# A change to a kernel

A Trainium2 kernel in raw Bass. Each change is traced through the code before it is run; then its result is given, and at the end why.

## The inputs

From the reference program:

~~~python
D_MODEL = 2048
BATCH = 1
SEQ = 256
DEPTH = 1
DEC_BATCH = 8
DEC_SEQ = 4
PAST_LEN = 1024
PAGE_SIZE = 128
A_HEADS = 8
A_DQK = 128
A_DV = 256
A_QK_W = A_HEADS * A_DQK
A_V_W = A_HEADS * A_DV
A_CHUNK = 64
GATE_CAP = 15.0
B_HEADS = 16
B_Q_LORA = 512
B_KV_LORA = 512
B_NOPE = 128
B_ROPE = 64
B_QK = B_NOPE + B_ROPE
B_V = 128
ROPE_THETA = 10000.0
Q_BLOCK = 128
ATTN_SCALE = B_QK ** -0.5
D_FF = 5632
CONV_W = 3
EPS = 1e-6
IN_SPLITS = (A_QK_W, A_QK_W, A_V_W, A_V_W, A_HEADS, A_HEADS, B_Q_LORA, B_KV_LORA, B_ROPE, D_MODEL, D_MODEL)
D_IN = sum(IN_SPLITS)
kernel_name = 'hybrid_mlstm_mla_convffn_step'
~~~

The reference program's inputs, by name, type and shape:

~~~text
x_prompt: float32 [1, 256, 2048]
x_sample: float32 [8, 4, 2048]
cache_kv_latent: float32 [1, 80, 128, 512]
cache_k_rope: float32 [1, 80, 128, 64]
state_mlstm_C: float32 [1, 8, 8, 128, 256]
state_mlstm_n: float32 [1, 8, 8, 128]
state_mlstm_m: float32 [1, 8, 8]
state_conv: float32 [1, 8, 2, 11264]
page_table: int32 [8, 8]
g_attn_norm: float32 [1, 2048]
w_in: float32 [1, 2048, 11344]
b_gates: float32 [1, 16]
g_q_a: float32 [1, 512]
w_uq: float32 [1, 512, 16, 192]
g_qk_nope_q: float32 [1, 128]
g_qk_rope_q: float32 [1, 32]
g_kv_a: float32 [1, 512]
w_uk: float32 [1, 512, 16, 128]
w_uv: float32 [1, 512, 16, 128]
g_qk_nope_k: float32 [1, 128]
g_qk_rope_k: float32 [1, 32]
g_mlstm_out: float32 [1, 2048]
w_branch_a: float32 [1, 2048, 2048]
w_branch_b: float32 [1, 2048, 2048]
w_out: float32 [1, 2048, 2048]
g_ffn_norm: float32 [1, 2048]
w_up: float32 [1, 2048, 11264]
w_conv: float32 [1, 3, 11264]
b_conv: float32 [1, 11264]
w_down: float32 [1, 5632, 2048]
~~~

## The kernel

This version passes the check below. Parts that the changes do not touch are left out, as marked.

~~~python
from contextlib import ExitStack
import math
import numpy as np
import concourse.bass as bass
from concourse import mybir
F32 = mybir.dt.float32
F32R = mybir.dt.float32r
I32 = mybir.dt.int32
ALU = mybir.AluOpType
ACT = mybir.ActivationFunctionType
AX = mybir.AxisListType
P = 128
D = 2048
KC = D // P
S_P, NB, S_S = 256, 8, 4
N_S = NB * S_S
T = S_P + N_S
# ... lines 18 to 21 left out
AH, DQK, DV = 8, 128, 256
BH, QL, KVL, NOPE, ROPE, BV = 16, 512, 512, 128, 64, 128
# ... lines 24 to 33 left out
O_I, O_CQ, O_CKV, O_KR, O_GA, O_GB = 6144, 6160, 6672, 7184, 7248, 9296
GRP = FC // 2
KD = GRP // 2
class At:
    def __init__(self, c, step=0, i=None):
        self.c, self.step, self.i = c, step, i
    def __add__(self, k):
        return At(self.c + k, self.step, self.i)
    def __sub__(self, k):
        return self + (-k)
    def of(self, mul=1, add=0):
        if self.i is None:
            return self.c * mul + add
        return self.i * (self.step * mul) + (self.c * mul + add)
    def div(self, n, add=0, mul=1):
        if self.i is None:
            return (self.c // n + add) * mul
        return self.i * (self.step // n * mul) + (self.c // n + add) * mul
    def mod(self, n):
        return self.c % n
def need(eng, sem, value):
    if isinstance(value, int) and value < 1:
        return
    eng.wait_ge(sem, value)
class Own:
    def __init__(self, sem):
        self.sem, self.count = sem, At(0)
    def step(self, eng, ins):
# ... lines 62 to 70 left out
def constants():
    parts, at, n = [], {}, 0
# ... lines 73 to 78 left out
        at[name] = (n, a.shape[0], a.shape[1])
# ... lines 80 to 115 left out
    first = (at, parts)
    parts, at, n = [], {}, 0
# ... lines 118 to 120 left out
    frm, to = row[:, None], row[None, :]
# ... lines 122 to 124 left out
def build(nc, A, O):
    ctx = ExitStack()
    def sb(stack, name, shape, dt=F32):
        return stack.enter_context(nc.sbuf_tensor(name, shape, dt))
    def lasting(name):
        return ctx.enter_context(nc.semaphore(name))
    phase_sems = []
    def sem(name):
        phase_sems.append(nc.alloc_semaphore(name=name))
        return phase_sems[-1]
# ... lines 135 to 146 left out
    with ctx:
        bank = [ctx.enter_context(nc.psum_tensor(f"bank{i}", [P, 512], F32)) for i in range(8)]
# ... lines 149 to 153 left out
        xnH = sb(ctx, "xnH", [P, KC, T], F32R)
        xnL = sb(ctx, "xnL", [P, KC, T], F32R)
# ... lines 156 to 158 left out
        def arena(name, shape, at, dt=F32):
# ... lines 160 to 180 left out
        def store(eng, dst, src, add=1):
# ... lines 182 to 186 left out
        w_in_v = A["w_in"][0].rearrange("(k p) n -> p k n", p=P)
        wa_v = A["w_branch_a"][0].rearrange("(k p) n -> p k n", p=P)
        wb_v = A["w_branch_b"][0].rearrange("(k p) n -> p k n", p=P)
# ... lines 190 to 195 left out
        w_done = lasting("w_done")
        z_free = [lasting(f"z_free{s}") for s in range(4)]
        def w_load(sp, n, view, col, width=P, k0=0, kc=KC):
            need(sp, w_lo, n.of(1, -3))
            slot = stage[:, n.mod(4), :].rearrange("p (k m) -> p k m", m=P)
            src = view[:, k0:k0 + kc, bass.ds(col, width)]
            sp.dma_start(slot[:, 0:kc, 0:width], src).then_inc(w_landed[n.mod(4)], 16)
        def split_hi(act, n, width=P, kc=KC):
            need(act, w_landed[n.mod(4)], n.div(4, 1, 16))
            need(act, w_done, n.of(1, -1))
            a = stage[:, n.mod(4), :].rearrange("p (k m) -> p k m", m=P)[:, 0:kc, 0:width]
            h = ws["hi"][:, n.mod(2), :].rearrange("p (k m) -> p k m", m=P)[:, 0:kc, 0:width]
            act.activation(h, a, ACT.Copy).then_inc(w_hi, 1)
        def split_lo(dve, n, width=P, kc=KC):
            need(dve, w_hi, n.of(1, 1))
            a = stage[:, n.mod(4), :].rearrange("p (k m) -> p k m", m=P)[:, 0:kc, 0:width]
            h = ws["hi"][:, n.mod(2), :].rearrange("p (k m) -> p k m", m=P)[:, 0:kc, 0:width]
            lo = ws["lo"][:, n.mod(2), :].rearrange("p (k m) -> p k m", m=P)[:, 0:kc, 0:width]
            dve.tensor_tensor(lo, a, h.bitcast(F32), ALU.subtract).then_inc(w_lo, 1)
        def block(pe, n, z, xH, xL, width=P, kc=KC, first=True, last=True, ready=None):
            need(pe, w_hi, n.of(1, 1))
            if first:
                need(pe, z_free[z.mod(4)], z.div(4))
            out = bank[z.mod(4)][0:width, 0:T]
            for k in range(kc):
                if ready is not None:
                    ready(k)
                hi = ws["hi"][:, n.mod(2), k * P:k * P + width]
                pe.matmul(out, hi, xH(k), start=first and k == 0, stop=False)
                pe.matmul(out, hi, xL(k), start=False, stop=False)
            need(pe, w_lo, n.of(1, 1))
            for k in range(kc):
                lo = ws["lo"][:, n.mod(2), k * P:k * P + width]
                mm = pe.matmul(out, lo, xH(k), start=False, stop=last and k == kc - 1)
            mm.then_inc(w_done, 1)
        ws = {"hi": w_hi_t, "lo": w_lo_t}
        N0 = 9
# ... lines 233 to 254 left out
        class Norm:
# ... lines 256 to 261 left out
            def add(self, pe, c):
# ... lines 263 to 281 left out
            def vector(self, dve):
# ... lines 283 to 285 left out
                for c in range(self.n):
                    if self.H is not None:
                        if c >= 2:
                            dve.wait_ge(nm["lo"], self.lo0() + c - 1)
                        dst = self.buf["y"][:, c % 2, :]
                    else:
                        dst = self.src[:, c, :]
# ... lines 293 to 300 left out
            def low(self, dve, c):
                dve.wait_ge(nm["hi"], self.h0 + c + 1)
                dve.tensor_tensor(self.L[:, c, :], self.buf["y"][:, c % 2, :], self.H[:, c, :].bitcast(F32), ALU.subtract).then_inc(nm["lo"], 1)
# ... lines 304 to 311 left out
        GW = 2 * BQK
        QCH, KCH, VCH = 0, BH // 2, BH // 2 + 4
# ... lines 314 to 316 left out
        with ExitStack() as heads:
# ... lines 318 to 397 left out
            with nc.Block() as blk:
                @blk.sync
                def _(sp):
# ... lines 401 to 435 left out
                    def chunk(i):
                        if i < 4:
                            sp.wait_ge(w_lo, N0 + i - 3)
                        else:
                            read(i - 4)
                        view, c0, width = ((uq_v, i * GW, GW) if i < KCH else (uk_v, (i - KCH) * 512, 512) if i < VCH else
                                           (uv_v, (i - VCH) * 512, 512))
                        sp.dma_start(chunk_of(i, width), view[:, :, c0:c0 + width]).then_inc(c_land[slot_of(i)], 16)
# ... lines 444 to 477 left out
                def _(pe):
# ... lines 479 to 550 left out
                    def squares(p):
# ... lines 552 to 557 left out
                        for a in range(2):
                            h = 2 * p + a
                            g, j = h % 4, h // 4
                            at = slice(a * ROPE, (a + 1) * ROPE)
# ... lines 562 to 625 left out
                    for h in range(BH + 3):
# ... lines 627 to 631 left out
                        if h == 1:
# ... lines 633 to 639 left out
                            for a in range(2):
                                at = slice(a * ROPE, (a + 1) * ROPE)
# ... lines 642 to 692 left out
                    def scores(p):
# ... lines 694 to 702 left out
                        for t, (c0, c1) in enumerate(((0, P), (P, 3 * P))):
# ... lines 704 to 706 left out
                            for a in range(2):
                                h = 2 * p + a
                                at = slice(a * ROPE, (a + 1) * ROPE)
# ... lines 710 to 729 left out
                    def step(p):
# ... lines 731 to 751 left out
                def _(act):
# ... lines 753 to 765 left out
                    def high(c):
                        act.wait_ge(x_y, c + 1)
                        act.activation(xnH[:, c, :], y[:, c % 2, :], ACT.Copy).then_inc(x_H, 1)
# ... lines 769 to 783 left out
                    def small(m):
# ... lines 785 to 789 left out
                        dst = cqT if m < 4 else ckvT
# ... lines 791 to 927 left out
                def _(pool):
                    for p in range(PAIRS):
                        for a in range(2):
                            h = 2 * p + a
                            pool.wait_ge(q_sq, h + 1)
                            pool.tensor_copy(smp[:, h, :], sqq[:, h % 4, S_P:]).then_inc(q_smp, 1)
                        pool.wait_ge(q_rsq, p + 1)
                        pool.tensor_copy(sqrS[:, p, :], sqr[:, p % 2, S_P:]).then_inc(q_smp, 1)
                    pool.wait_ge(c_done, PAIRS)
                    for h in range(BH):
                        pool.wait_ge(k_sq, h + 1)
                        pool.tensor_copy(sqkS[:, h, :], sqk[:, h % 4, S_P:]).then_inc(k_smp, 1)
                @blk.vector
                def _(dve):
# ... lines 942 to 956 left out
                    def low(c):
                        dve.wait_ge(x_H, c + 1)
                        dve.tensor_tensor(xnL[:, c, :], y[:, c % 2, :], xnH[:, c, :].bitcast(F32), ALU.subtract).then_inc(x_L, 1)
# ... lines 960 to 1103 left out
        with ExitStack() as ph:
# ... lines 1105 to 1172 left out
            with nc.Block() as blk:
                @blk.sync
                def _(sp):
                    def load(b, j):
                        v = sp.value_load(page[0:1, bass.ds(b.of(NPG, j), 1)], min_val=0, max_val=NPOOL - 1)
                        dst = latf[:, b.mod(2), j]
                        need(sp, f_o, b.of(NJ, j + 1 - 2 * NJ))
                        sp.dma_start(dst[:, 0:KVL], lat_v[bass.ds(v, 1)].rearrange("o p c -> (o p) c")).then_inc(f_in[b.mod(2)][j // HALF], 16)
                        sp.dma_start(dst[:, KVL:], kr_v[bass.ds(v, 1)].rearrange("o p c -> (o p) c")).then_inc(f_in[b.mod(2)][j // HALF], 16)
# ... lines 1182 to 1218 left out
                def _(pe):
# ... lines 1220 to 1227 left out
                    def keys(b, j):
                        a = j % 2
                        pe.wait_ge(f_lo, b.of(NPG, j + 1))
                        for g in range(4):
# ... lines 1232 to 1235 left out
                            for k in range(LC):
                                h, lo = latH[:, a, k * P:(k + 1) * P], latL[:, a, k * P:(k + 1) * P]
# ... lines 1238 to 1241 left out
                    def scores(b, j):
# ... lines 1243 to 1249 left out
                        for k in range(LC):
                            h, lo = latH[:, a, k * P:(k + 1) * P], latL[:, a, k * P:(k + 1) * P]
# ... lines 1252 to 1374 left out
                def _(act):
                    def hi(b, j):
                        act.wait_ge(f_t, b.of(NPG, j + 1))
                        need(act, f_s, b.of(NPG, j - 1))
                        act.activation(sqr[:, j % 2, :], latf[:, b.mod(2), j, KVL:], ACT.Square, accum_out=ssr[:, b.mod(2), j:j + 1])
                        act.activation(latH[:, j % 2, :], bank[4][:], ACT.Copy).then_inc(f_hi, 1)
                        act.activation(rT[:, j % 2, :], bank[7][0:ROPE, 0:P], ACT.Copy).then_inc(f_rt, 1)
# ... lines 1382 to 1442 left out
                def _(dve):
# ... lines 1444 to 1446 left out
                    def lo(b, j):
                        dve.wait_ge(f_hi, b.of(NPG, j + 1))
                        dve.tensor_tensor(latL[:, j % 2, :], bank[4][:], latH[:, j % 2, :].bitcast(F32), ALU.subtract).then_inc(f_lo, 1)
# ... lines 1450 to 1489 left out
                    def total(b):
                        a = b.mod(2)
                        dve.wait_ge(f_ex, b.of(2, 2))
                        dve.tensor_reduce(psums[:, a, :], sc[:, a, 0:NPG, :].rearrange("p j q -> p q j"), AX.X, ALU.add).then_inc(f_p8, 1)
                        dve.wait_ge(f_p8, b.of(1, 1))
                        dve.tensor_tensor(psums[0:N_S, a, :], psums[0:N_S, a, :], sc[0:N_S, a, NPG, :], ALU.add).then_inc(f_ps, 1)
                    def inverse(b, at=6):
                        dve.wait_ge(f_sum, b.of(1, 1))
                        dve.reciprocal(rs[:, b.mod(2):b.mod(2) + 1], bank[at][:, 0:1]).then_inc(f_rs, 1)
                    def out(b):
# ... lines 1500 to 1503 left out
                        dve.tensor_scalar(ol[:], bank[6][:], rs[:, a:a + 1], None, ALU.mult).then_inc(f_ol, 1)
# ... lines 1505 to 1534 left out
                    def gates(j):
                        b6 = bank[6]
                        if j == 0:
                            dve.wait_ge(g_in, 16 * 6)
                            dve.tensor_tensor(g3[:], gate_tok[:], gb[:].unsqueeze(1).broadcast_to([P, 3, 2 * AH]), ALU.add).then_inc(g_cp, 1)
# ... lines 1540 to 1549 left out
                        if j == 2:
# ... lines 1551 to 1554 left out
                            for i in range(2):
                                src, dst = run_s[:, i % 2], run_s[:, 1 - i % 2]
                                dve.tensor_tensor(dst[:, :, 2:], src[:, :, 2:], src[:, :, 1 - i:5 - i], ALU.max)
                                for s in range(4 * i, 4 * i + 4):
                                    src, dst = run[:, s % 2], run[:, 1 - s % 2]
# ... lines 1560 to 1568 left out
                        if j == 4:
# ... lines 1570 to 1579 left out
                            dve.tensor_tensor(dif[0:N_S, 7, :], m0s[:], M[0:N_S, 1, 2, :], ALU.subtract).then_inc(g_cp, 1)
                        if j == 6:
# ... lines 1582 to 1584 left out
                            dve.tensor_tensor(decm[:], dif[0:N_S, 7, :].unsqueeze(1).broadcast_to([N_S, NB, AH]),
                                              C("first_of_b").unsqueeze(2).broadcast_to([N_S, NB, AH]), ALU.mult).then_inc(g_a, 1)
# ... lines 1587 to 1598 left out
                    for g in range(4):
                        if g == 2:
                            lo(At(0), 0)
                        dve.wait_ge(uk_hi, g + 1)
                        dve.tensor_tensor(ukL[:, :, g * GC:(g + 1) * GC], uk_stage(g),
                                          ukH[:, :, g * GC:(g + 1) * GC].bitcast(F32), ALU.subtract).then_inc(uk_lo, 1)
                    dve.wait_ge(f_sn, 1)
                    dve.tensor_tensor(scn[:], bank[5][0:N_S, :].rearrange("p (b h s) -> p b h s", b=NB, h=BH),
                                      rk_new[0:N_S].unsqueeze(1).unsqueeze(3).broadcast_to([N_S, NB, BH, S_S]), ALU.mult).then_inc(f_sn1, 1)
                    dve.wait_ge(f_sn1, 1)
                    dve.tensor_tensor(scn[:], scn[:], new_seen.unsqueeze(2).broadcast_to([N_S, NB, BH, S_S]), ALU.add).then_inc(f_scn, 1)
                    middle, end = batches(batch)
                    with dve.Fori(1, NB // 2 - 1) as i:
# ... lines 1612 to 1617 left out
                    out(At(NB - 1))
                    out_turned(At(NB - 1))
                    dve.wait_ge(f_uv, 2)
                    dve.tensor_copy(ol[:, 0:2 * P], bank[0][:, 0:2 * P]).then_inc(f_hq, 1)
# ... lines 1622 to 1633 stand in the diff
            so = sb(ph, "so", [P, 2, T])
            kw = sb(ph, "kw", [P, 3, DQK])
            vt = sb(ph, "vt", [P, 3, DVE_ + 1])
            W = sb(ph, "W", [P, 416])
            sc_ = sb(ph, "sc_m", [P, 4 * P])
            nmr = sb(ph, "nmr", [AH, T])
            qm = sb(ph, "qm", [P, NB, N_S])
# ... lines 1641 to 1652 left out
            H = {x: sem("h_" + x) for x in names}
            c_in = [sem("c_in0"), sem("c_in1")]
            c_out = [sem("c_out0"), sem("c_out1")]
            cp_out = [sem("cp_out0"), sem("cp_out1")]
            seen_t, seen_t_s = C("seen_t"), C("seen_t_s")
            LAST = AH - 1
# ... lines 1659 to 1664 stand in the diff
                with eng.Fori(1, AH // 2 - 1) as i:
                    for s in range(2):
# ... lines 1667 to 1678 stand in the diff
                        sp.dma_start(Cs[:, a, :, 0:DV], A["state_mlstm_C"][0][:, bass.ds(h.of(), 1)].rearrange("b o d v -> d (b o) v")).then_inc(c_in[a], 16)
                        head_load(sp, h, 4)
# ... lines 1681 to 1687 stand in the diff
                    sp.wait_ge(H["fin"], 1)
                    store(sp, O["mlstm_n_p"][0, 0], n_tr[0:AH, :])
                    store(sp, O["mlstm_n_s"][0].rearrange("b h d -> (b h) d"), n_tr[AH:, :])
                    all_stored(sp)
                @blk.tensor
                def _(pe):
                    def step(h, j):
                        a = h.mod(2)
                        if j == 0:
                            read_out(pe, h, 2)
                            need(pe, H["csu"], h.of(NB))
                            for t in range(3):
                                tr = pe.transpose(bank[4][:, t * P:(t + 1) * P], kT_[:, a, t * P:(t + 1) * P], ident)
                            tr.then_inc(H["t"], 1)
                            for t in range(3):
                                tr = pe.transpose(bank[5][:, t * P:(t + 1) * P], vT_[:, 0, t * P:(t + 1) * P], ident)
                            tr.then_inc(H["t"], 1)
                        if j == 1:
                            pe.wait_ge(H["kw"], h.of(3, 3))
                            read_out(pe, h, 3)
                            for t in range(3):
                                tr = pe.transpose(bank[4][:, t * P:(t + 1) * P], vT_[:, 1, t * P:(t + 1) * P], ident)
                            tr.then_inc(H["t"], 1)
                            pe.wait_ge(H["vc0"], h.of(1, 1))
                            pe.matmul(bank[5][:, 0:S_P], kT_[:, a, 0:P], qT_[:, a, 0:S_P], start=True, stop=True)
                            pe.matmul(bank[5][:, S_P:3 * P], kT_[:, a, P:S_P], qT_[:, a, P:S_P], start=True, stop=True)
                            pe.matmul(bank[5][0:N_S, 3 * P:3 * P + N_S], kT_[:, a, S_P:T], qT_[:, a, S_P:], start=True, stop=True)
# ... lines 1715 to 1717 left out
                        if j == 2:
# ... lines 1719 to 1721 left out
                            pe.wait_ge(c_in[a], h.div(2, 1, 16))
# ... lines 1723 to 1742 left out
                        if j >= 4:
# ... lines 1744 to 1748 left out
                            else:
                                pe.wait_ge(H["csu"], h.of(NB, 4))
                            for g in range(4):
                                at = slice(g * N_S, (g + 1) * N_S)
# ... lines 1753 to 1762 stand in the diff
                    pe.wait_ge(H["ncp"], AH)
                    pe.wait_ge(H["nall"], AH)
                    pe.transpose(bank[4][0:AH + NB * AH, 0:P], n_all[:], ident).then_inc(H["t"], 1)
                @blk.scalar
                def _(act):
                    def evac(h, n, j):
                        a = h.mod(2)
                        z = bank[n.mod(4)][:, 0:T]
                        act.wait_ge(w_done, n.of(1, 1))
                        if j == 0:
                            need(act, H["num"], h.of(1, -1))
                            need(act, H["qm"], h.of(1, -1))
                            ins = act.activation(qT_[:, a, :], z, ACT.Copy)
                        elif j == 1:
                            act.activation(kT_[:, a, 0:S_P], z[:, 0:S_P], ACT.Copy, scale=DQK ** -0.5)
                            ins = act.activation(kT_[:, a, S_P:].rearrange("p (g s) -> p g s", g=4), z[:, S_P:].unsqueeze(1).broadcast_to([P, 4, N_S]),
                                                 ACT.Copy, scale=DQK ** -0.5)
                        elif j < 4:
                            need(act, H["t"], h.of(3))
                            act.activation(vT_[:, j - 2, 0:S_P], z[:, 0:S_P], ACT.Copy)
                            ins = act.activation(vT_[:, j - 2, S_P:].rearrange("p (g s) -> p g s", g=4), z[:, S_P:].unsqueeze(1).broadcast_to([P, 4, N_S]), ACT.Copy)
                        else:
                            need(act, H["y"], h.of(2))
                            ins = act.activation(so[:, j - 4, :], z, ACT.Sigmoid)
                        ins.then_inc(z_free[n.mod(4)], 1)
# ... lines 1788 to 1790 left out
                    def step(h, j):
# ... lines 1792 to 1814 left out
                        if j == 3:
                            for c in range(2):
                                act.wait_ge(H["y"], h.of(2, c + 1))
                                act.activation(haH[:, bass.ds(h.of(2, c), 1), :].rearrange("p o t -> p (o t)"), yh[:, c, :], ACT.Copy).then_inc(H["H"], 1)
                            act.wait_ge(H["cp"], h.of(1, 1))
                            act.wait_ge(cp_out[a], h.div(2, 1, 16))
                            act.activation(Cp[:, a, :], bank[6][:, 0:DVE_], ACT.Copy).then_inc(H["cpe"], 1)
                            act.wait_ge(H["cpe"], h.of(1, 1))
                            act.dma_start(O["mlstm_C_p"][0, 0, bass.ds(h.of(), 1)].rearrange("o d v -> (o d) v"), Cp[:, a, 0:DV]).then_inc(cp_out[a], 16)
                            act.activation(n_all[:, bass.ds(h.of(), 1)], Cp[:, a, DV:], ACT.Copy).then_inc(H["nall"], 1)
                        if j == 5:
# ... lines 1826 to 1836 stand in the diff
                        act.wait_ge(c_out[a], 8 * AH)
                        act.wait_ge(cp_out[a], 8 * AH + 16)
                @blk.gpsimd
                def _(pool):
                    def step(h, j):
                        if j == 0:
                            a = h.mod(2)
                            read_out(pool, h, 0)
                            need(pool, H["num"], h.of())
                            pool.tensor_tensor(qm[:], qT_[:, a, S_P:].unsqueeze(1).broadcast_to([P, NB, N_S]),
                                               C("cols_of_b").rearrange("p (b s) -> p b s", b=NB), ALU.mult).then_inc(H["qm"], 1)
                            pool.wait_ge(H["kw"], h.of(3, 3))
                            need(pool, H["cs"], h.of(2))
                            pool.tensor_tensor(km[:], kw[:, 2, :].unsqueeze(1).broadcast_to([P, 2, DQK]),
                                               C("row_of").unsqueeze(2).broadcast_to([P, 2, DQK]), ALU.mult).then_inc(H["km"], 1)
                    def heads_(h, n, blocks, chain):
                        if chain:
                            step(h - 1, 0)
                    head_pairs(pool, heads_)
                @blk.vector
                def _(dve):
                    def step(h, j):
                        a = h.mod(2)
                        col = bass.ds(h.of(), 1)
                        if j == 0:
# ... lines 1862 to 1864 left out
                            for t in range(3):
                                dve.tensor_scalar(kw[:, t, :], bank[4][:, t * P:(t + 1) * P], gwk[:, t, col], None, ALU.mult).then_inc(H["kw"], 1)
                            dve.wait_ge(c_in[a], h.div(2, 1, 16))
                            dve.tensor_copy(Cs[:, a, :, DV:].rearrange("p b o -> p (b o)"), nT[:, :, col].rearrange("p b o -> p (b o)")).then_inc(H["nc"], 1)
                        if j == 1:
                            dve.wait_ge(H["nm"], h.of(1, 1))
                            nm_ = bank[6]
                            dve.scalar_tensor_tensor(W[:, 0:S_P], nm_[:, 0:S_P], ga[:, 0, col], seen_t, ALU.add, ALU.min).then_inc(H["w"], 1)
                            dve.scalar_tensor_tensor(W[:, S_P:3 * P], nm_[:, P:S_P], ga[:, 1, col], seen_t[:, 0:P], ALU.add, ALU.min).then_inc(H["w"], 1)
                            dve.scalar_tensor_tensor(W[0:N_S, 3 * P:], nm_[0:N_S, S_P:T], ga[0:N_S, 2, col], seen_t_s, ALU.add, ALU.min).then_inc(H["w"], 1)
                            dve.wait_ge(H["ex"], h.of(2, 2))
                            dve.tensor_tensor(sc_[:, 0:3 * P], bank[5][:, 0:3 * P], W[:, 0:3 * P], ALU.mult).then_inc(H["sc"], 1)
                            dve.tensor_tensor(sc_[0:N_S, 3 * P:].rearrange("p (g s) -> p g s", g=4),
                                              bank[5][0:N_S, 3 * P:3 * P + N_S].unsqueeze(1).broadcast_to([N_S, 4, N_S]),
                                              W[0:N_S, 3 * P:].unsqueeze(1).broadcast_to([N_S, 4, N_S]), ALU.mult).then_inc(H["sc"], 1)
                        if j == 2:
                            dve.wait_ge(H["ds"], h.of(1, 1))
                            dve.tensor_tensor(ns[:], bank[7][:, 0:DVE_], dws[:], ALU.add).then_inc(H["dn"], 1)
                            dve.wait_ge(H["dn"], h.of(7, 1))
                            srcs = (bank[4], bank[6], ns)
                            for t in range(3):
                                dve.tensor_scalar(dn[:, t:t + 1], srcs[t][:, DV:DVE_], -1.0, gem[:, t, col], ALU.mult, ALU.max).then_inc(H["dn"], 1)
# ... lines 1887 to 1892 left out
                            for t in range(3):
                                dve.tensor_scalar(hn[:, t, :], srcs[t][:, 0:DV], dn[:, t:t + 1], None, ALU.mult).then_inc(H["hn"], 1)
# ... lines 1895 to 1897 left out
                            for t in range(3):
                                dve.tensor_scalar(hn[:, t, :], hn[:, t, :], ssm[:, t:t + 1], None, ALU.mult).then_inc(H["hs"], 1)
                        if j == 3:
                            for c in range(2):
# ... lines 1902 to 1904 left out
                                dve.scalar_tensor_tensor(yh[:, c, :], bank[4 + c][:, 0:T], vec[:, bass.ds(h.of(2, G_ML + c), 1)], so[:, c, :],
                                                         ALU.mult, ALU.mult).then_inc(H["y"], 1)
                            for c in range(2):
                                dve.wait_ge(H["H"], h.of(2, c + 1))
                                at = bass.ds(h.of(2, c), 1)
                                dve.tensor_tensor(haL[:, at, :].rearrange("p o t -> p (o t)"), yh[:, c, :],
                                                  haH[:, at, :].rearrange("p o t -> p (o t)").bitcast(F32), ALU.subtract).then_inc(H["L"], 1)
                        if j >= 4:
                            dve.wait_ge(H["cs"], h.of(2, j - 3))
                            for g in range(4):
                                b = 4 * (j - 4) + g
                                c_ = Cs[:, a, b, :]
                                dve.scalar_tensor_tensor(c_, c_, decb[:, b, col], bank[4 + g][:, 0:DVE_], ALU.mult, ALU.add).then_inc(H["csu"], 1)
                        if j == 5:
                            dve.wait_ge(H["csu"], h.of(NB, NB))
# ... lines 1920 to 1929 stand in the diff
                    dve.memset(ssm[:], 1.0).then_inc(H["one"], 1)
                    dve.wait_ge(H["one"], 3)
                    for a in range(2):
                        dve.memset(Cp[:, a, :], 0.0).then_inc(cp_out[a], 16)
                    head_pairs(dve, heads_)
                    dve.wait_ge(H["t"], 3 * AH + 1)
# ... lines 1936 to 1946 stand in the diff
            w_load(sp, c + (N_O + m), wo_v, c.of(P, m * P))
        def chunk_loop(eng, body, n, per):
# ... lines 1949 to 2039 stand in the diff
        CR = 2 * NB + CW + 1
        QF = 2 * FC // 8
        EXT = 2 + S_P + NB * (2 + S_S)
        CE = EXT - 2
        NX = GRP - KC
        PER_G = 2 * GRP + 2 * KC
        cv = sb(ctx, "cv", [P, 2 * FC, CR + 2])
        axH = sb(ctx, "axH", [P, NX, T], F32R)
        axL = sb(ctx, "axL", [P, NX, T], F32R)
        rin = nc.alloc_sbuf_tensor_at("rin", [CR, 2, QF * P], F32, offset=nc.sbuf_base - 8 * NX * T)
        xb = sb(ctx, "xb", [P, 2, T])
        e = sb(ctx, "e", [P, 2, 2, EXT])
        cc = sb(ctx, "cc", [P, 2, 2, EXT])
        sqs = nc.alloc_sbuf_tensor_at("sqs", [P, 3, T], F32, offset=nc.sbuf_base - 16 * EXT)
        acc = sqs[:, 2, :]
        sg = sb(ctx, "sg_f", [P, 2, CE])
        a32 = sb(ctx, "a32", [P, 2, T])
        rb = sb(ctx, "rb_f", [P, T])
        cvo, yb, yl = out_rows[:, 0:18 * P].rearrange("p (r m) -> p r m", m=P), out_rows[:, 18 * P:24 * P], out_rows[:, 24 * P:30 * P]
        yb, yl = (b.rearrange("p (t m) -> p t m", t=3) for b in (yb, yl))
        rin_in, r_t, r_ev = [sem("rin_in0"), sem("rin_in1")], sem("r_t"), sem("r_ev")
        xb_in = [sem("xb_in0"), sem("xb_in1")]
        n_H, n_L, n_sq, n_acc, n_sum, n_rt, n_r = (sem("fn_" + x) for x in ("H", "L", "sq", "acc", "sum", "rt", "r"))
        (u_zero, u_prev, u_new, u_id, u_cv, u_sg, u_g, u_a, u_H, u_L) = (
            sem("u_" + x) for x in ("zero", "prev", "new", "id", "cv", "sg", "g", "a", "H", "L"))
        c_t, c_ev, c_out, y_t, y_ev, y_out, y_last, y_mid = (sem(x) for x in ("cv_t", "cv_ev", "cv_out", "y_t", "y_ev", "y_out", "y_last", "y_mid"))
# ... lines 2066 to 2069 left out
        def up_at(g, j, m):
            return At(N_U + PER_G * g + 2 * j.c + m, 2 * j.step, j.i)
        def down_at(g, c, m):
            return At(N_U + PER_G * g + 2 * GRP + 2 * c.c + m, 2 * c.step, c.i)
        def up_count(g, j, m):
            return At(2 * GRP * g + 2 * j.c + m, 2 * j.step, j.i)
        def conv_row(g, j, m):
            return j.of(1, g * GRP + m // 2 + m % 2 * FC)
        def up_load(sp, g, j, m):
            w_load(sp, up_at(g, j, m), up_v, j.of(P, (g * GRP + m // 2) * P + m % 2 * FF))
        def down_load(sp, g, c, m):
            w_load(sp, down_at(g, c, m), down_v, c.of(P, m // 2 * P), k0=g * GRP + m % 2 * KD, kc=KD)
# ... lines 2082 to 2100 left out
        with nc.Block() as blk:
            @blk.sync
            def _(sp):
# ... lines 2104 to 2111 left out
                for c in range(KC):
# ... lines 2113 to 2116 left out
                    if c >= 2:
                        n = At(N_O + c - 2)
                        sp.wait_ge(z_free[n.mod(4)], n.div(4, 1))
# ... lines 2120 to 2147 left out
            def _(pe):
# ... lines 2149 to 2160 left out
                def first_block(n):
# ... lines 2162 to 2164 left out
                    for k in range(KC):
                        pe.wait_ge(n_L, k + 1)
                        hi = ws["hi"][:, n.mod(2), k * P:(k + 1) * P]
# ... lines 2168 to 2173 left out
                    for k in range(KC):
                        lo = ws["lo"][:, n.mod(2), k * P:(k + 1) * P]
# ... lines 2176 to 2234 left out
            def _(act):
# ... lines 2236 to 2239 left out
                def high(c):
                    n = At(N_O + c)
                    act.wait_ge(z_free[n.mod(4)], n.div(4, 1))
                    act.activation(xnH[:, c, :], hT[:, c, :], ACT.Copy, scale=vec[:, G_FFN + c:G_FFN + c + 1]).then_inc(n_H, 1)
                    need(act, n_acc, c - 1)
                    act.activation(sqs[:, c % 2, :], hT[:, c, :], ACT.Square).then_inc(n_sq, 1)
# ... lines 2246 to 2315 left out
            def _(pool):
# ... lines 2317 to 2350 left out
            def _(dve):
# ... lines 2352 to 2356 left out
                def low(c):
                    dve.wait_ge(n_H, c + 1)
                    dve.scalar_tensor_tensor(xnL[:, c, :], hT[:, c, :], vec[:, G_FFN + c:G_FFN + c + 1], xnH[:, c, :].bitcast(F32),
                                             ALU.mult, ALU.subtract).then_inc(n_L, 1)
# ... lines 2361 to 2373 left out
                for g in range(2):
                    def up(j, beyond=False):
                        for m in range(4):
# ... lines 2377 to 2393 left out
                            if m % 2:
                                k = At(GRP * g + j.c + a, j.step, j.i)
                                gate, val = cc[:, 0, a, :], cc[:, 1, a, :]
# ... lines 2397 to 2406 left out
                    def down(c):
                        for m in range(4):
# ... lines 2409 to 2411 left out
                            h_ = chunk(hT, c + m // 2)
# ... lines 2413 to 2429 left out
def kernel(**inputs):
# ... lines 2431 to 2434 left out
    for name, value in inputs.items():
        a = np.ascontiguousarray(value)
        arrays[f"in_{name}_dram"] = a
        ins[name] = nc.dram_tensor(f"in_{name}_dram", a.shape, mybir.dt.from_np(a.dtype), kind="ExternalInput").ap()
# ... lines 2439 to 2443 left out
~~~

## The check

Each version is built for the chip and then run in the instruction-level simulator with its race detector on. The run must end, and the outputs must be finite and agree with the reference within bounds. A version can fail by a data race, a semaphore race, a deadlock, NaN or inf, wrong values, a read of memory that it has not written, or a refusal by the build. The simulator fills memory that was never written with NaN and refuses most reads of bytes that still belong to an earlier tile.

## Change 1, to the kernel above

~~~diff
--- before.py
+++ after.py
@@ -1622,12 +1622,16 @@
                     split_lo(dve, At(N0))
         kept.close()
         recycle()
-        def branch_load(sp, c, m, n0, view, gate):
-            w_load(sp, At(n0 + 2 * c.c + m, 2 * c.step, c.i), w_in_v if m % 2 else view, c.of(P, m // 2 * P + (gate if m % 2 else 0)))
+        N_A = N0 + 6 * AH
+        GATES = 8
+        def a_load(sp, i):
+            c, gate = (i, True) if i < GATES else (i - GATES, False) if i < 2 * GATES else (i // 2, i % 2 == 1)
+            w_load(sp, At(N_A + i), w_in_v if gate else wa_v, c * P + (O_GA if gate else 0))
         haH = sb(ctx, "haH", [P, KC, T], F32R)
         haL = sb(ctx, "haL", [P, KC, T], F32R)
         DVE_ = DV + 1
         with ExitStack() as ph:
+            early = sb(ph, "early_gates", [P, GATES, T])
             qT_ = sb(ph, "qT_m", [P, 2, T])
             kT_ = sb(ph, "kT_m", [P, 2, 3 * P])
             vT_ = sb(ph, "vT_m", [P, 2, 3 * P])
@@ -1659,6 +1663,8 @@
             def read_out(eng, h, j):
                 n = At(N0 + 6 * h.c + j, 6 * h.step, h.i)
                 eng.wait_ge(z_free[n.mod(4)], n.div(4, 1))
+            def steps(h):
+                return GATES if h.i is None and h.c == AH else 6
             def head_pairs(eng, body):
                 body(At(0), At(N0), True, False)
                 body(At(1), At(N0 + 6), True, True)
@@ -1667,12 +1673,14 @@
                         body(At(s, 2, i), At(N0 + 6 * s, 12, i), True, True)
                 body(At(LAST - 1), At(N0 + 6 * (LAST - 1)), True, True)
                 body(At(LAST), At(N0 + 6 * LAST), True, True)
-                body(At(AH), None, False, True)
+                body(At(AH), At(N_A), True, True)
             with nc.Block() as blk:
                 @blk.sync
                 def _(sp):
                     def heads_(h, n, blocks, chain):
-                        if not blocks:
+                        if h.i is None and h.c == AH:
+                            for m in range(4, GATES + 4):
+                                a_load(sp, m)
                             return
                         a = h.mod(2)
                         need(sp, c_out[a], h.div(2, 0, 16))
@@ -1681,7 +1689,7 @@
                         head_load(sp, h, 5)
                         for m in range(4):
                             if n.i is None and h.c == LAST:
-                                branch_load(sp, At(0), m, N0 + 6 * AH, wa_v, O_GA)
+                                a_load(sp, m)
                             else:
                                 head_load(sp, h + 1, m)
                     head_pairs(sp, heads_)
@@ -1753,10 +1761,10 @@
                                 mm = pe.matmul(bank[4 + g][:, 0:DVE_], km[at, i, :], vt[at, 2, 0:DVE_], start=True, stop=True)
                             mm.then_inc(H["cs"], 1)
                     def heads_(h, n, blocks, chain):
-                        for j in range(6):
+                        for j in range(steps(h)):
                             if blocks:
                                 block(pe, n + j, n + j, lambda k: xnH[:, k, :], lambda k: xnL[:, k, :])
-                            if chain:
+                            if chain and j < 6:
                                 step(h - 1, j)
                     pe.wait_ge(xn_back, 32)
                     head_pairs(pe, heads_)
@@ -1826,11 +1834,15 @@
                             act.wait_ge(H["csu"], h.of(NB, NB))
                             act.dma_start(O["mlstm_C_s"][0][:, bass.ds(h.of(), 1)].rearrange("b o d v -> d (b o) v"), Cs[:, a, :, 0:DV]).then_inc(c_out[a], 16)
                     def heads_(h, n, blocks, chain):
-                        for j in range(6):
+                        for j in range(steps(h)):
                             if blocks:
                                 split_hi(act, n + (j + 1))
-                                evac(h, n + j, j)
-                            if chain:
+                                if h.i is None and h.c == AH:
+                                    act.wait_ge(w_done, N_A + j + 1)
+                                    act.activation(early[:, j, :], bank[(N_A + j) % 4][:, 0:T], ACT.Sigmoid).then_inc(z_free[(N_A + j) % 4], 1)
+                                else:
+                                    evac(h, n + j, j)
+                            if chain and j < 6:
                                 step(h - 1, j)
                     head_pairs(act, heads_)
                     for a in range(2):
@@ -1920,10 +1932,10 @@
                             dve.tensor_copy(n_all[:, AH:].rearrange("p (b h) -> p b h", h=AH)[:, :, col].rearrange("p b o -> p (b o)"),
                                             Cs[:, a, :, DV:].rearrange("p b o -> p (b o)")).then_inc(H["ncp"], 1)
                     def heads_(h, n, blocks, chain):
-                        for j in range(6):
+                        for j in range(steps(h)):
                             if blocks:
                                 split_lo(dve, n + (j + 1))
-                            if chain:
+                            if chain and j < 6:
                                 step(h - 1, j)
                     dve.memset(vt[:, :, DV:], 1.0).then_inc(H["one"], 1)
                     dve.memset(dn[:], 1.0).then_inc(H["one"], 1)
@@ -1936,11 +1948,9 @@
                     dve.tensor_copy(n_tr[:], bank[4][0:AH + NB * AH, 0:P]).then_inc(H["fin"], 1)
         recycle()
         hT = sb(ctx, "hT", [P, KC, T])
-        N_A = N0 + 6 * AH
         N_B = N_A + 2 * KC
         N_O = N_B + 2 * KC
         N_U = N_O + KC
-        HC = 2
         def chunk(t, c):
             return t[:, bass.ds(c.of(), 1), :].rearrange("p o t -> p (o t)")
         def out_load(sp, c, m):
@@ -1949,91 +1959,123 @@
             with eng.Fori(0, n // per - 1) as i:
                 body(At(0, per, i))
             body(At(n - per))
-        def branch(n0, view, gate, first, next_load, prelude, tag):
-            with ExitStack() as ph:
-                sg = sb(ph, "sg" + tag, [P, 2, T])
-                br = sb(ph, "br" + tag, [P, 2, T])
-                b_m, b_a, b_h, b_l = (sem(x + tag) for x in ("b_m", "b_a", "b_h", "b_l"))
-                pieces = prelude(ph)
-                def at(c, m):
-                    return At(n0 + 2 * c.c + m, 2 * c.step, c.i)
-                with nc.Block() as blk:
-                    @blk.sync
-                    def _(sp):
-                        pieces["sync"](sp)
-                        def body(c):
-                            for m in range(4):
-                                if c.i is None and c.c == KC - 2:
-                                    next_load(sp, m)
-                                else:
-                                    branch_load(sp, c + 2, m, n0, view, gate)
-                        chunk_loop(sp, body, KC, 2)
-                    @blk.tensor
-                    def _(pe):
-                        pieces["tensor"](pe)
-                        def body(c):
-                            for m in range(4):
-                                H_, L_ = (xnH, xnL) if m % 2 else (haH, haL)
-                                block(pe, at(c, m), at(c, m), lambda k: H_[:, k, :], lambda k: L_[:, k, :])
-                        chunk_loop(pe, body, KC, 2)
-                    @blk.scalar
-                    def _(act):
-                        pieces["scalar"](act)
-                        def body(c):
-                            for m in range(4):
-                                split_hi(act, at(c, m + 1))
-                                if m % 2:
-                                    n = at(c, m)
-                                    act.wait_ge(w_done, n.of(1, 1))
-                                    need(act, z_free[at(c, m - 1).mod(4)], at(c, m - 1).div(4))
-                                    act.activation(sg[:, m // 2, :], bank[n.mod(4)][:, 0:T], ACT.Sigmoid).then_inc(z_free[n.mod(4)], 1)
-                        chunk_loop(act, body, KC, 2)
-                        if not first:
-                            for c in range(KC):
-                                act.wait_ge(b_a, c + 1)
-                                act.activation(haH[:, c, :], hT[:, c, :], ACT.Copy).then_inc(b_h, 1)
-                    @blk.vector
-                    def _(dve):
-                        pieces["vector"](dve)
-                        def body(c):
-                            for m in range(4):
-                                split_lo(dve, at(c, m + 1))
-                                if m % 2:
-                                    z, g = at(c, m - 1), at(c, m)
-                                    dve.wait_ge(z_free[g.mod(4)], g.div(4, 1))
-                                    dst = chunk(hT, c + m // 2) if first else br[:, m // 2, :]
-                                    dve.tensor_tensor(dst, bank[z.mod(4)][:, 0:T], sg[:, m // 2, :], ALU.mult).then_inc(z_free[z.mod(4)], 1)
-                                    if not first:
-                                        dve.wait_ge(z_free[z.mod(4)], z.div(4, 1))
-                                        h_ = chunk(hT, c + m // 2)
-                                        dve.tensor_tensor(h_, h_, br[:, m // 2, :], ALU.add).then_inc(b_a, 1)
-                        chunk_loop(dve, body, KC, 2)
-                        if not first:
-                            for c in range(KC):
-                                dve.wait_ge(b_h, c + 1)
-                                dve.tensor_tensor(haL[:, c, :], hT[:, c, :], haH[:, c, :].bitcast(F32), ALU.subtract).then_inc(b_l, 1)
         hbs = ctx.enter_context(ExitStack())
+        hbH = sb(hbs, "hbH", [P, BH, T], F32R)
         hb = sb(hbs, "hb", [P, BH, T])
-        hb_in, hb_h, hb_l = sem("hb_in"), sem("hb_h"), sem("hb_l")
-        def fetch(ph):
-            def load(sp):
+        hbL = nc.alloc_sbuf_tensor_at("hbL", [P, BH, T], F32R, offset=nc.sbuf_base - 4 * BH * T)
+        sg = sb(hbs, "sg", [P, 2, T])
+        br = sb(hbs, "br", [P, 2, T])
+        hb_in, hb_h, hb_l, b_a, b_h, b_l = (sem(x) for x in ("hb_in", "hb_h", "hb_l", "b_a", "b_h", "b_l"))
+        HB_PIECES = [(2, 0, 3), (3, 3, 6), (4, 6, 9), (5, 9, 12), (6, 12, 14), (7, 14, 16)]
+        def at_a(c, m):
+            return At(N_A + 2 * c.c + m, 2 * c.step, c.i)
+        def at_b(c, m):
+            return At(N_B + 2 * c.c + m, 2 * c.step, c.i)
+        def a_bodies(eng, body):
+            with eng.Fori(GATES // 2, KC // 2) as i:
+                body(At(0, 2, i))
+        def b_bodies(eng, body):
+            body(At(0))
+            with eng.Fori(1, KC // 2) as i:
+                body(At(0, 2, i))
+        with nc.Block() as blk:
+            @blk.sync
+            def _(sp):
                 for s in range(2):
                     sp.wait_ge(e_st[s], 16 * (BH // 4 + 1 - s))
                 sp.dma_start(hb[:], hb_dram).then_inc(hb_in, 16)
-            return {"sync": load,
-                    "tensor": lambda pe: None, "scalar": lambda act: None, "vector": lambda dve: None}
-        branch(N_A, wa_v, O_GA, True, lambda sp, m: branch_load(sp, At(0), m, N_B, wb_v, O_GB), fetch, "_a")
-        def attention_parts(ph):
-            def hi(act):
-                act.wait_ge(hb_in, 16)
-                for q in range(0, BH, HC):
-                    act.activation(haH[:, q:q + HC, :], hb[:, q:q + HC, :], ACT.Copy).then_inc(hb_h, 1)
-            def lo(dve):
-                for q in range(0, BH, HC):
-                    dve.wait_ge(hb_h, q // HC + 1)
-                    dve.tensor_tensor(haL[:, q:q + HC, :], hb[:, q:q + HC, :], haH[:, q:q + HC, :].bitcast(F32), ALU.subtract).then_inc(hb_l, 1)
-            return {"sync": lambda sp: None, "tensor": lambda pe: pe.wait_ge(hb_l, BH // HC), "scalar": hi, "vector": lo}
-        branch(N_B, wb_v, O_GB, False, lambda sp, m: out_load(sp, At(0), m), attention_parts, "_b")
+                for i in range(GATES + 4, 2 * KC):
+                    a_load(sp, i)
+                for c in range(KC):
+                    for m in range(2):
+                        w_load(sp, At(N_B + 2 * c + m), w_in_v if m else wb_v, c * P + (O_GB if m else 0))
+                for m in range(4):
+                    out_load(sp, At(0), m)
+            @blk.tensor
+            def _(pe):
+                for i in range(GATES):
+                    n = At(N_A + GATES + i)
+                    block(pe, n, n, lambda k: haH[:, k, :], lambda k: haL[:, k, :])
+                def pair_a(c):
+                    for m in range(4):
+                        H_, L_ = (xnH, xnL) if m % 2 else (haH, haL)
+                        block(pe, at_a(c, m), at_a(c, m), lambda k: H_[:, k, :], lambda k: L_[:, k, :])
+                a_bodies(pe, pair_a)
+                pe.wait_ge(hb_l, len(HB_PIECES))
+                def pair_b(c):
+                    for m in range(4):
+                        H_, L_ = (xnH, xnL) if m % 2 else (hbH, hbL)
+                        block(pe, at_b(c, m), at_b(c, m), lambda k: H_[:, k, :], lambda k: L_[:, k, :])
+                b_bodies(pe, pair_b)
+            @blk.scalar
+            def _(act):
+                for i in range(GATES):
+                    split_hi(act, At(N_A + GATES + i + 1))
+                    for j, q0, q1 in HB_PIECES:
+                        if j == i:
+                            act.wait_ge(hb_in, 16)
+                            act.activation(hbH[:, q0:q1, :], hb[:, q0:q1, :], ACT.Copy).then_inc(hb_h, 1)
+                def gate(n, m):
+                    act.wait_ge(w_done, n.of(1, 1))
+                    act.activation(sg[:, m // 2, :], bank[n.mod(4)][:, 0:T], ACT.Sigmoid).then_inc(z_free[n.mod(4)], 1)
+                def pair_a(c):
+                    for m in range(4):
+                        split_hi(act, at_a(c, m + 1))
+                        if m % 2:
+                            z = at_a(c, m - 1)
+                            need(act, z_free[z.mod(4)], z.div(4))
+                            gate(at_a(c, m), m)
+                a_bodies(act, pair_a)
+                def high(q):
+                    act.wait_ge(b_a, q.of(1, 1))
+                    act.activation(chunk(haH, q), chunk(hT, q), ACT.Copy).then_inc(b_h, 1)
+                def pair_b(c):
+                    for m in range(4):
+                        split_hi(act, at_b(c, m + 1))
+                        if m % 2:
+                            z = at_b(c, m - 1)
+                            need(act, z_free[z.mod(4)], z.div(4))
+                            gate(at_b(c, m), m)
+                        elif m or c.c or c.i is not None:
+                            high(c + (m // 2 - 1))
+                b_bodies(act, pair_b)
+                high(At(KC - 1))
+            @blk.vector
+            def _(dve):
+                for i in range(GATES):
+                    n = At(N_A + GATES + i)
+                    split_lo(dve, n + 1)
+                    for j, (p, q0, q1) in enumerate(HB_PIECES):
+                        if p == i:
+                            dve.wait_ge(hb_h, j + 1)
+                            dve.tensor_tensor(hbL[:, q0:q1, :], hb[:, q0:q1, :], hbH[:, q0:q1, :].bitcast(F32), ALU.subtract).then_inc(hb_l, 1)
+                    dve.wait_ge(w_done, n.of(1, 1))
+                    dve.tensor_tensor(hT[:, i, :], bank[n.mod(4)][:, 0:T], hT[:, i, :], ALU.mult).then_inc(z_free[n.mod(4)], 1)
+                def pair_a(c):
+                    for m in range(4):
+                        split_lo(dve, at_a(c, m + 1))
+                        if m % 2:
+                            z, g = at_a(c, m - 1), at_a(c, m)
+                            dve.wait_ge(z_free[g.mod(4)], g.div(4, 1))
+                            dve.tensor_tensor(chunk(hT, c + m // 2), bank[z.mod(4)][:, 0:T], sg[:, m // 2, :], ALU.mult).then_inc(z_free[z.mod(4)], 1)
+                a_bodies(dve, pair_a)
+                def low(q):
+                    dve.wait_ge(b_h, q.of(1, 1))
+                    dve.tensor_tensor(chunk(haL, q), chunk(hT, q), chunk(haH, q).bitcast(F32), ALU.subtract).then_inc(b_l, 1)
+                def pair_b(c):
+                    for m in range(4):
+                        split_lo(dve, at_b(c, m + 1))
+                        if m % 2:
+                            z, g = at_b(c, m - 1), at_b(c, m)
+                            dve.wait_ge(z_free[g.mod(4)], g.div(4, 1))
+                            dve.tensor_tensor(br[:, m // 2, :], bank[z.mod(4)][:, 0:T], sg[:, m // 2, :], ALU.mult).then_inc(z_free[z.mod(4)], 1)
+                            dve.wait_ge(z_free[z.mod(4)], z.div(4, 1))
+                            h_ = chunk(hT, c + m // 2)
+                            dve.tensor_tensor(h_, h_, br[:, m // 2, :], ALU.add).then_inc(b_a, 1)
+                        elif m or c.c or c.i is not None:
+                            low(c + (m // 2 - 1))
+                b_bodies(dve, pair_b)
+                low(At(KC - 1))
         hbs.close()
         def attention_ready(pe, c, k):
             return
~~~

### Trace

1. Hunks in order.
 - `branch_load` goes; `N_A = N0 + 6 * AH` moves up, `GATES = 8`, `a_load` and the tile `early` [P, 8, T] (first in `ph`) arrive.
 - `steps(h)` gives 8 for h = AH; `head_pairs` ends with `body(At(AH), At(N_A), True, True)`.
 - sync: body AH loads pieces 4..11; body LAST loads 0..3.
 - tensor, scalar, vector `heads_`: 8 trips for AH, blocks in banks 0..3, ACT writes `early` and raises `z_free`.
 - `N_A` and `HC` leave their old place; `branch` and its two calls go.
 - One new block replaces them: `hbH`, `hb`, `hbL` over `hb`, `sg`, `br`, semaphores `hb_in, hb_h, hb_l, b_a, b_h, b_l`.

2. Numbering. N0 = 9, so N_A = 57, N_B = 89, N_O = 121. In `a_load`, pieces 0..7 are gate columns 0..7 (blocks 57..64), 8..15 are `wa_v` columns 0..7 (65..72), 16..31 alternate value and gate of columns 8..15 (73..88). In `pair_a` the loop `eng.Fori(GATES // 2, KC // 2)` is exclusive at the top, since `chunk_loop` runs to n // per - 1 and then adds the last body. So i = 4..7, c = 8, 10, 12, 14 and `at_a` = 57 + m + 4i: 73..76 first, 85..88 last. The view order (even value, odd gate) agrees with `H_, L_ = (xnH, xnL) if m % 2 else (haH, haL)`. `b_bodies` gives 89..92, then i = 1..7 up to 120. Closed.

3. Loads. Body LAST loads 57..60, AH 61..68, the new block 69..88, then 89..120, then `out_load` 121..124. Every n occurs once and in order, so `w_landed[n.mod(4)]` at 16 * (n // 4 + 1) counts correctly. AH's last load, 68, needs `w_lo` >= 65, raised by the low split of 64 in vector trip j = 6. No circle.

4. Splits. Body LAST at j = 5 splits 51 + 6 = 57. AH splits 58..65, the straight loop 66..73, `pair_a` 74..89, `pair_b` 90..121. Thus 121 is split on leaving, with four loads ahead, just as the old final branch left it. Closed.

5. `z_free` during AH. Does block 57 find bank 1 free? It needs 57 // 4 = 14; blocks 1, 5, ..., 53 make 14 releases and `evac` releases 53. Block 61 needs 15, given by ACT's copy of 57 into `early[:, 0]`. Trips j = 6 and 7 are blocks 63 and 64; `chain and j < 6` leaves step(7, j) at six trips. Those steps use banks 4..7 and the blocks banks 0..3, so no collision. `evac` with its head waits is skipped for AH, which only removes waits on ring buffers that AH does not write.

6. `z_free` after AH. Block 65 needs `z_free[1]` >= 16, given by 61. DVE releases 65..72 once each. Block 69 needs 17 (DVE after 65), 73 needs 18 (DVE after 69). Can ACT's and DVE's increments of one semaphore change places? ACT raises `z_free[2]` for 74 only after `w_done` >= 75, and block 74 itself waited for 18, which includes DVE's release of 70. Ordered.

7. `sg` reuse. For m = 1 at i = 5, z = 77 and ACT waits for `z_free[1]` >= 19, which is DVE's release of 73, the read of `sg[:, 0]`. For m = 3, z = 79 needs 19 on bank 3, the release of 75. In `pair_b`, z = 89 needs 22 on bank 1, the release of 85. Closed.

8. `early` read through the name `hT`. DVE does `tensor_tensor(hT[:, i, :], bank, hT[:, i, :], ALU.mult)` for i = 0..7, and nothing writes `hT` by that name first. Do the bytes hold the gates? `early` is the first tensor on `ph`, opened directly after `haL`; `ph` closes and `hT` is the next allocation on `ctx`. With the bump pointer that `nc.sbuf_base` exposes, both start at one offset; early[:, j] and hT[:, j] are each at 1152 * j bytes. Between them, `hbH` and `hb` start at +18432, so the DMA into `hb` does not reach 0..9215. The other `ph` tensors start at +9216 and of `hT` overlap only chunks 8..15, which are written before they are read.

9. Order and status of that read. The ACT write lies in the earlier `nc.Block`; `haH` and `haL` cross the same block boundary. Independently, ACT raises `z_free` with each early write and PE waits for it: 57's count 15 is met before block 61, and `w_done` of 65 follows it. For 61..64, blocks 65..68 wait for their counts and DVE waits for those blocks. So early[i] is ordered before DVE's read for i = 0..7 by semaphores alone. The bytes are written, so there is no NaN. Whether a freed raw tensor's bytes are refused under the new name is not shown by any printed line; this remains a risk.

10. `hbL` on `hb`. The offset is `nc.sbuf_base - 4 * BH * T` directly after `hb`, 18432 bytes, so they coincide. DVE reads hb[q0:q1] and hbH, and writes hbL in the same elements. ACT's read precedes through `hb_h`; its later pieces are other chunks. Pieces 0-3, 3-6, 6-9, 9-12, 12-14, 14-16 cover all 16 and each side walks them in trips 2..7. PE waits for `hb_l` >= 6 before block 89. DVE's fp32 two-input op has no 2-port mode by the Trainium skill's VectorE page, so aligned in-place use is one ascending pass.

11. `high` and `low` inside `pair_b`. c = 0, m = 0 is skipped; m = 2 takes q = 0; c = 2 takes 1 and 2; c = 14 takes 13 and 14; 15 follows. Could ACT wait for ever on `b_a` >= 1 at c = 0, m = 2? DVE's addition at m = 1 needs `w_hi` for 91 and ACT's gate of 90, both issued by ACT at m = 1. So it proceeds. `high` overwrites `haH`; the last PE reads of it are block 87, and block 90's `w_done` precedes `b_a` = 1. DVE writes `haL` later still. Closed.

12. DVE read after write. The skill's VectorE page says its drain does not make such a read safe. `br` is read after `dve.wait_ge(z_free[z.mod(4)], z.div(4, 1))`, raised by its own write. hT chunks from the first part are read again only after PE blocks that waited on their `z_free`. Closed.

13. Space. The new block holds 2 * 18432 + 2 * 2304 = 41472 bytes above `hT`; the printed FFN tensors, from `cv` to `rb_f`, take about 39 KB there. The ctx and arena lines are left out, so no total can be formed. `early` adds 9216 to the mLSTM phase, whose printed tensors are about 30 KB with it. Operand legality: activation into F32R and one-PSUM-input DVE ops are in forms already used.

14. Weighing. Counts, banks, splits and ring reuse agree through the changed blocks. The riskiest access is `hT[:, i, :]` as an input holding `early`; placement closes it by `early` being first on `ph`, and order by the `z_free` wait of `block`. Remaining risks are a refusal of that renamed read and unseen space totals. Forecast: it passes.

Verdict before the run: it passes the check (chance of passing: 73 in 100).

### Result

The version read memory that it had not written, or went out of bounds.

~~~text
RuntimeError: Attempt to read data for sbuf tensor hT (id: 116) accessed memory that's potentially conflicting with
  - early_gates (line 128, 
~~~

## Trying a fix

Step 9 left exactly this as a risk: `hT` (id: 116) reads bytes that `early_gates`, created at line 128, wrote; the message is cut after that line. DVE's gate operand must use the writer's name, and `alloc_sbuf_tensor_at`, as for `hbL`, keeps that name valid after `ph` closes.

~~~diff
--- before.py
+++ after.py
@@ -1632,5 +1632,6 @@
         DVE_ = DV + 1
         with ExitStack() as ph:
-            early = sb(ph, "early_gates", [P, GATES, T])
+            early_room = sb(ph, "early_room", [P, GATES, T])
+            early = nc.alloc_sbuf_tensor_at("early_gates", [P, GATES, T], F32, offset=nc.sbuf_base - 4 * GATES * T)
             qT_ = sb(ph, "qT_m", [P, 2, T])
             kT_ = sb(ph, "kT_m", [P, 2, 3 * P])
@@ -2051,5 +2052,5 @@
                             dve.tensor_tensor(hbL[:, q0:q1, :], hb[:, q0:q1, :], hbH[:, q0:q1, :].bitcast(F32), ALU.subtract).then_inc(hb_l, 1)
                     dve.wait_ge(w_done, n.of(1, 1))
-                    dve.tensor_tensor(hT[:, i, :], bank[n.mod(4)][:, 0:T], hT[:, i, :], ALU.mult).then_inc(z_free[n.mod(4)], 1)
+                    dve.tensor_tensor(hT[:, i, :], bank[n.mod(4)][:, 0:T], early[:, i, :], ALU.mult).then_inc(z_free[n.mod(4)], 1)
                 def pair_a(c):
                     for m in range(4):
~~~

ACT writes and DVE reads the gates through `early`, and each chunk passes to `hT` only when DVE writes its product, so no read crosses names. `early_room` reserves the same 9216 bytes and is never accessed, so space and counts stay. The offset puts `early[:, i]` exactly on `hT[:, i]`, an aligned elementwise overwrite. The risks are a refusal of the lasting alias and a later fault that the stopped run hid; a pass is likelier. Chance of passing: 80 in 100.

The patched version passed the check.

The run confirms that the mismatch of names was the fault and that the change, with both hunks together, passes; the patched version was not run on a chip. DVE still reads the same bytes, so the patch only quiets the check; it adds no order and gives up nothing of the change.

## Why change 1 failed

The rule comes from the check's text: most reads of bytes that still belong to an earlier tile are refused, whatever their offset and order. Before the change no gate crossed from one tensor to another: ACT wrote `sg` and DVE read `sg` within one block, and the first branch's product was the first write of each `hT` chunk.

On a chip the bytes would likely be the gates: `early` comes first in `ph`, straight after `haL`, and `hT` then takes that place, with the `z_free` and `w_done` waits ordering write before read. Not run.

The trace in hindsight. Step 8 found the deciding read and answered only whether the bytes hold the gates. Step 9 then left the question open: "Whether a freed raw tensor's bytes are refused under the new name is not shown by any printed line". That is false: the check's text states the refusal, and the new input `hT[:, i, :]` has no earlier writer of that name. Step 14 let placement and order close that access, kept the refusal only as a remaining risk, and forecast a pass, which was wrong: neither placement nor order answers a question of ownership.

Step 10 is different: `hbL` also lies over `hb`, but DVE writes each `hbL` piece before PE reads it, under the name `hbL`; the patched version keeps this. The recounted block numbers, 57 to 64 for the early gates and 65 to 72 for their values, hold.

Step 13's space remark settled nothing either way, and the result did not turn on it.

To carry over. When a change carries data from one phase to the next by freeing a tensor and allocating another over any of its bytes, check that those bytes are written under the new name before they are read under it, or read them through the tensor that wrote them; matching offsets and ordered semaphores do not satisfy this simulator.
